# A change to a kernel

A Trainium2 kernel in raw Bass. Each change is traced through the code before it is run; then its result is given, and at the end why.

## The inputs

From the reference program:

~~~python
D_MODEL = 1024
BATCH = 1
SEQ = 256
DEPTH = 2
N_HEADS_MLA = 8
MLA_QK_NOPE = 64
MLA_QK_ROPE = 32
MLA_V = 64
MLA_Q_RANK = 768
MLA_KV_RANK = 256
MLA_QK = MLA_QK_NOPE + MLA_QK_ROPE
N_HEADS_SB = 8
SB_HEAD = 64
N_HEADS_MOBA = 8
MOBA_HEAD = 64
MOBA_BLOCK = 256
MOBA_TOPK = 3
MOBA_Q_CHUNK = 32
Q_BLOCK = 128
ROPE_THETA = 500000.0
PARTIAL_ROPE_DIM = MOBA_HEAD // 4
D_FF = 4 * D_MODEL
N_BRANCH = 3
EPS = 1e-6
NEG_INF = -1e30
W_MLA = N_HEADS_MLA * MLA_V
W_SB = N_HEADS_SB * SB_HEAD
W_MOBA = N_HEADS_MOBA * MOBA_HEAD
IN_SPLITS = (MLA_Q_RANK, MLA_KV_RANK, MLA_QK_ROPE, 3 * W_SB, 3 * W_MOBA, N_BRANCH * D_MODEL)
D_IN = sum(IN_SPLITS)
SPLIT_POINTS = [int(v) for v in np.cumsum(IN_SPLITS)[:-1]]
HEAD_DIM = 64
FOX_HEADS = 4
NSA_HEADS = 8
NSA_KV_GROUPS = 2
DIL_HEADS = 4
MIX_WIDTH = (FOX_HEADS + NSA_HEADS + DIL_HEADS) * HEAD_DIM
DIL_PATTERNS = ((128, 1), (512, 4), (2048, 16))
ROPE_DIM = HEAD_DIM // 4
CMP_BLOCK = 32
CMP_STRIDE = 16
CMP_HIDDEN = 4 * HEAD_DIM
def setup_inputs(seed=0):
    out = dict(first_inputs(seed))
    for name, value in second_inputs(seed + 1).items():
        if name != "x":
            out[name + "_2"] = value
    return out
def setup_inputs(seed=0):
    import zlib
    import numpy as np
    out = dict(_drawn_inputs(seed))
    spreads = {}
    factors = {'norm1_g': 4.941,
     'norm2_g': 2.817,
     'q_norm_g': 8.0,
     'kv_norm_g': 8.0,
     'b_nsa_gate_2': 22.605,
     'cmp_pos_k_2': 8.0,
     'conv_b_2': 5.143}
    for name, (base, spread) in spreads.items():
        noise = np.random.default_rng([zlib.crc32(name.encode()), seed]).standard_normal(out[name].shape)
        drawn = base * np.exp(spread * noise) if base else spread * noise
        out[name] = __import__('jax').numpy.asarray(drawn.astype(out[name].dtype))
    for name, factor in factors.items():
        out[name] = (out[name] * factor).astype(out[name].dtype)
    return out
~~~

## The kernel

This version passes the check below. Parts that the changes do not touch are left out, as marked.

~~~python
import contextlib
import math
import numpy as np
import concourse.bass as bass
from concourse import mybir
F32 = mybir.dt.float32
F32R = mybir.dt.float32r
I32 = mybir.dt.int32
ACT = mybir.ActivationFunctionType
ALU = mybir.AluOpType
AX = mybir.AxisListType
P = 128
S, D, DEPTH = 256, 1024, 2
T = S // P
KD = D // P
# ... lines 16 to 18 left out
HD = 64
NH = 8
NOPE, ROPE = 64, 32
QK = NOPE + ROPE
QR, KVR = 768, 256
ATT = QR + KVR + ROPE + 6 * NH * HD
# ... lines 25 to 28 left out
ATT_W = 464
UQ_W = NH * QK // 2
FOX, NSA, GRP, DIL = 4, 8, 2, 4
# ... lines 32 to 42 left out
NCMP = (S - CMP_L) // CMP_ST + 1
FF2 = 2816
CH = FF2 // P
WU = 4096
SLOTS = 3
QUARTERS = 4
# ... lines 49 to 81 left out
    after = np.where(i[None, :] > i[:, None], 0.0, NEG)
# ... lines 83 to 86 left out
        seen = ends[None, :] <= t * P + i[:, None]
        c[:, C_CMASK + t * NCMP:C_CMASK + (t + 1) * NCMP] = seen
        c[:, C_CADD + t * NCMP:C_CADD + (t + 1) * NCMP] = np.where(seen, 0.0, NEG)
    for at, rot in ((0, ROPE), (16, HD // 4), (24, HD // 4)):
# ... lines 91 to 93 left out
def two_blocks(nc, x_in, c_in, positions, w_ada, b_ada, norm1_g, norm2_g, w_in, q_norm_g, w_uq,
# ... lines 95 to 97 left out
               table, out, LAYERS1=DEPTH, LAYERS2=DEPTH):
    ctx = contextlib.ExitStack()
    with ctx:
        def sb(name, shape, dt=F32):
            return ctx.enter_context(nc.sbuf_tensor(name, shape, dt))
        def sem(name):
            return ctx.enter_context(nc.semaphore(name))
# ... lines 105 to 111 left out
        with contextlib.ExitStack() as first:
            featT, oT, kvm, pT, gates, ring = [first.enter_context(nc.sbuf_tensor(n, shape, F32)) for n, shape in shared]
        featT_r, oT_r, kvm_r, pT_r, gates_r, ring_r = [sb(n + "_r", shape, F32R) for n, shape in shared]
# ... lines 115 to 144 left out
        featF = oT[:, 0:8, :]
        featL = oT_r[:, 0:8, :]
        kvm_flat = kvm_r[:, :, :].rearrange("p t n -> p (t n)")
        high = [kvm_flat[:, 0:1024], kvm_flat[:, 1024:2048],
# ... lines 149 to 177 left out
        banks = [ctx.enter_context(nc.psum_tensor(f"bank{n}", [P, 512], F32)) for n in range(8)]
        class Tiles:
            def __init__(self, name, own):
                self.banks = own
                self.full = sem(f"{name}_full")
                self.read = sem(f"{name}_read")
        for_act = Tiles("for_act", banks[0:2])
        for_dve = Tiles("for_dve", banks[2:6])
        outputs = Tiles("outputs", banks[6:8])
# ... lines 187 to 209 left out
        part_ready = sem("part_ready")
# ... lines 211 to 216 left out
        p_ready = sem("p_ready")
        sb_log, sb_raw, sb_keep = sem("sb_log"), sem("sb_raw"), sem("sb_keep")
# ... lines 219 to 225 stand in the diff
        stick_tile0, conv_tile0 = [], []
        fox_in, fox_log, fox_lf = sem("fox_in"), sem("fox_log"), sem("fox_lf")
        nsa_in, nsa_exp = sem("nsa_in"), sem("nsa_exp")
        win_ready = sem("win_ready")
# ... lines 230 to 238 stand in the diff
            return w[n0 * P:n1 * P, c0:c1].rearrange("(k p) n -> p k n", p=P)
        def slot_view(u, k, n, of=ring):
            return of[:, u % SLOTS, 0:k * n].rearrange("p (k n) -> p k n", k=k)
        units = []
        in_2_done = []
        def plain(w, k0, k1, c0, c1, reader="pe"):
# ... lines 245 to 251 stand in the diff
                for c0, c1 in cols:
# ... lines 253 to 271 stand in the diff
                plain(w_uq[l], 0, QR // P, UQ_W * u, UQ_W * u + UQ_W)
            plain(w_ukv[l], 0, KVR // P, 0, 2 * NH * HD)
            for w in (w_o_mla, w_o_sb, w_o_moba):
                plain(w[l], 0, 4, 0, D)
# ... lines 276 to 282 stand in the diff
                split(w_ff2[l], (0, D), rows=(4 * u, 4 * u + 4), per=1)
        for l in range(LAYERS2):
            for u in range(6):
                split(w_in_2[l], (IN2_W * u, IN2_W * u + IN2_W))
            in_2_done.append(sum(it["split"] for it in units))
            for w in (cw1_k, cw1_v):
                plain(w[l], 0, 16, 0, CMP_H)
            for u in range(2):
                cols = slice(512 * u, 512 * u + 512)
                w = w_out_2[l]
                lo = FOX * HD
                lower = w[lo:lo + 4 * HD, cols].rearrange("(j p) n -> p j n", p=HD)
                upper = w[lo + 4 * HD:lo + 8 * HD, cols].rearrange("(j p) n -> p j n", p=HD)
                units.append(dict(k=KD, n=512, reader="pe", split=0, parts=[
                    (slice(0, P), slice(0, 2), slice(0, 512), rows_of(w, 0, 2, cols.start, cols.stop)),
                    (slice(0, HD), slice(2, 6), slice(0, 512), lower),
                    (slice(HD, P), slice(2, 6), slice(0, 512), upper),
                    (slice(0, P), slice(6, 8), slice(0, 512), rows_of(w, 6, 8, cols.start, cols.stop))]))
            for j in range(CH // 2):
                a0, b0 = 256 * j, FF2 + 256 * j
                split(w_up[l], (a0, a0 + 256), (b0, b0 + 256))
            for k0 in range(0, CH, 4):
                split(w_down[l], (0, D), rows=(k0, min(k0 + 4, CH)), per=1)
        loads, rests, read_by = [0] * SLOTS, [0] * SLOTS, {"pe": 0, "dve": 0}
        for u, it in enumerate(units):
            n = len(it["parts"])
            it["first"] = n // 2 if it["split"] else n
            loads[u % SLOTS] += 16 * it["first"]
            rests[u % SLOTS] += 16 * (n - it["first"])
            read_by[it["reader"]] += 1
# ... lines 313 to 329 stand in the diff
                    q += 1
        def units_for(reader):
            return iter([it for it in units if it["reader"] == reader])
        def turn(src, rows, *dst, scale=1.0):
            return dict(src=src, rows=rows, dst=dst, scale=scale)
        def cols_of(src, c0, n):
            return [src[:, t, c0:c0 + n] for t in range(T)]
# ... lines 337 to 340 left out
        def whole(n, rows=P):
            return (0, rows, flat(n))
        def job(heads, scale, chunk, mask=C_CAUS, weight=False, first=True, last=True, cmp=None):
            return dict(heads=heads, scale=scale, chunk=chunk, mask=mask, weight=weight, first=first, last=last, cmp=cmp)
        def head(q, k, v, gate=None):
            return dict(q=q, k=k, v=v, gate=gate)
        SC = 1 / math.sqrt(HD)
        mla_turns = [turn(cols_of(qmla, h * QK, QK), QK, whole(h, QK)) for h in range(NH)] + \
                    [turn([k_mla[:, t, h, :] for t in range(T)], QK, whole(NH + h, QK)) for h in range(NH)]
        mla_jobs = [job([head(flat(h)[0:QK, :], flat(NH + h)[0:QK, :], v_mla[:, :, h * HD:(h + 1) * HD])
                         for h in (2 * j, 2 * j + 1)], 1 / math.sqrt(QK), j) for j in range(NH // 2)]
        sb_turns = [turn(cols_of(proj, SB0 + j * P, P), P, *padded(2 * j), scale=SC) for j in range(4)] + \
                   [turn(cols_of(proj, SB0 + NH * HD + j * P, P), P, whole(j)) for j in range(4)]
        moba_turns = [turn(cols_of(proj, MB0 + j * P, P), P, *padded(2 * j)) for j in range(4)] + \
                     [turn(cols_of(proj, MB0 + NH * HD + j * P, P), P, whole(4 + j)) for j in range(4)]
# ... lines 356 to 358 left out
        fox_turns = [turn([faug[:, t, a, h, :] for t in range(T)], AUG, whole(FOX * a + h, AUG))
                     for a in range(2) for h in range(FOX)]
        nsa_turns = [turn([nq[:, t, j, :, :].rearrange("p g d -> p (g d)") for t in range(T)], P, *padded(2 * j))
                     for j in range(4)] + \
                    [turn(cols_of(proj2, KS, P), P, whole(8)), turn(cols_of(proj2, KW, P), P, whole(9))]
        dil_turns = [turn(cols_of(proj2, DQ + j * P, P), P, *padded(8 + 2 * j)) for j in range(2)] + \
                    [turn(cols_of(proj2, DK + j * P, P), P, whole(10 + j)) for j in range(2)]
        second_jobs = []
        for j in range(DIL // 2):
            second_jobs.append(job([head(qz[:, 8 + h, :], flat(10 + j), proj2[:, :, DV + h * HD:DV + (h + 1) * HD])
# ... lines 369 to 371 left out
        for j in range(NSA // 2):
            for br, (vb, kt) in enumerate(((VS, 8), (VW, 9))):
                second_jobs.append(job([head(qz[:, 2 * j + g, :], flat(kt), proj2[:, :, vb + g * HD:vb + (g + 1) * HD],
# ... lines 375 to 382 left out
            def more(self, s, k=1):
                key = s.name
                self.n[key] = self.n.get(key, 0) + k
                self.eng.wait_ge(s, self.n[key])
        @block.sync
        def _(sp):
# ... lines 389 to 409 left out
            for u in range(SLOTS, len(units)):
                last = units[u - SLOTS]
                sp.wait_ge(used_by[last["reader"]], last["turn"])
                load_unit(units[u])
# ... lines 414 to 426 left out
            sp.wait_ge(part_ready, LAST_PART)
            sp.dma_start(out[0].rearrange("(t p) n -> p t n", p=P), x[:, :, :]).then_inc(out_stored, 16)
            sp.wait_ge(out_stored, 16)
        x1 = PARTS1 * LAYERS1 + (4 if LAYERS1 else 0)
# ... lines 431 to 434 left out
        def _(pool):
            seen = Seen(pool)
            chain = [0]
            def link(ins):
                chain[0] += 1
                ins.then_inc(pool_chain, 1)
                pool.wait_ge(pool_chain, chain[0])
# ... lines 442 to 447 left out
            def load_rows(a, b):
                pool.dma_start(rowbc[:, 0, :], a.partition_broadcast(P)).then_inc(bc_loaded, 16)
                pool.dma_start(rowbc[:, 1, :], b.partition_broadcast(P)).then_inc(bc_loaded, 16)
# ... lines 451 to 454 left out
            def rstd_parts(need):
                for t in range(T):
                    seen.more(squares, need[t])
                    link(pool.tensor_scalar(stat[:, 4 + t:5 + t], stat[:, 2 * t:2 * t + 1], 1.0 / D, EPS, ALU.mult, ALU.add))
# ... lines 459 to 484 stand in the diff
                    n = i % NSM
# ... lines 486 to 492 left out
            pool.memset(qz[:, :, :], 0.0).then_inc(zeroed, 1)
# ... lines 494 to 537 stand in the diff
            seen = Seen(pe)
            made = {id(for_act): 0, id(for_dve): 0, id(outputs): 0}
            owed = []
            cut = iter(split_units)
            mine = units_for("pe")
            def claim(ring_):
                n = made[id(ring_)]
                made[id(ring_)] = n + 1
# ... lines 546 to 549 left out
            def mm(o, a, b, start=True, stop=True, full=None):
                ins = pe.matmul(o, a, b, start=start, stop=stop, skip_group_check=True)
                if full is not None:
                    ins.then_inc(full, 1)
# ... lines 554 to 556 left out
            def flip(o, a, full=None):
                n = a.shape[0]
                ins = pe.transpose(o, a, ident[0:n, 0:n])
                if full is not None:
                    ins.then_inc(full, 1)
                elif owed:
                    ins.then_inc(*owed.pop(0))
            def weights():
                it = next(mine)
                pe.wait_ge(w_loaded[it["slot"]], it["loaded"])
                return it["view"], it["k"], it["n"]
            def flip_features(ready, parts=False):
                for t in range(T):
                    seen.more(ready)
                    for j, r in enumerate((for_act, for_dve)):
                        b, _n = claim(r)
# ... lines 573 to 580 stand in the diff
                for r in (for_act, for_dve):
                    pe.wait_ge(r.read, made[id(r)])
            all_parts = [(t, c) for t in range(T) for c in range(0, KD, 4)]
            fresh = set()
            def features(c, tiles):
# ... lines 586 to 599 stand in the diff
                mm(o, a[0], b[0], start, False)
                mm(o, a[0], b[1], False, False)
                mm(o, a[1], b[0], False, stop, full)
            def feature_parts(c, cols):
                return featT_r[:, c, cols], featL[:, c, cols]
            def tokens_by_quarters(rings):
                get, n = next_quarters()
                open_ = [claim(r)[0] for r in rings]
                for j in range(QUARTERS):
                    w = get(j)
                    for t in range(T):
                        for kk in range(2):
                            c = 2 * j + kk
                            features(c, [t])
                            three(open_[t][:, 0:n], feature_parts(c, slice(t * P, t * P + P)), (w[0][:, kk, :], w[1][:, kk, :]),
                                  c == 0, c == KD - 1, rings[t].full if c == KD - 1 else None)
                    owed.append((quarter_used, 1))
                owed.append((w_used, 1))
            def tokens_by_tiles(r):
                get, n = next_quarters()
                for t in range(T):
                    b, _n = claim(r)
                    for j in range(QUARTERS):
                        w = get(j)
                        for kk in range(2):
                            c = 2 * j + kk
                            features(c, [t])
                            three(b[:, 0:n], feature_parts(c, slice(t * P, t * P + P)), (w[0][:, kk, :], w[1][:, kk, :]),
                                  c == 0, c == KD - 1, r.full if c == KD - 1 else None)
                        if t:
                            owed.append((quarter_used, 1))
                owed.append((w_used, 1))
            def channels(r, by_quarters):
                get, n = next_quarters()
                both = slice(0, S)
                if by_quarters:
                    open_ = [claim(r)[0] for _ in range(2)]
                    steps = [(j, (0, 1)) for j in range(QUARTERS)]
                else:
                    open_ = [None, None]
                    steps = [(j, (i,)) for i in range(2) for j in range(QUARTERS)]
                for j, tiles in steps:
                    w = get(j)
                    for i in tiles:
                        if open_[i] is None:
                            open_[i] = claim(r)[0]
                        for f in range(2):
                            cols = slice((2 * i + f) * P, (2 * i + f + 1) * P)
# ... lines 648 to 675 left out
            def linear_deep(chunks):
                owner = [for_dve, for_dve, outputs, outputs]
                open_ = [claim(r)[0] for r in owner]
                for c0 in range(0, chunks, 4):
# ... lines 680 to 685 left out
                    for i, kk in steps:
                        t, cols = i // 2, slice(i % 2 * 512, i % 2 * 512 + 512)
# ... lines 688 to 695 left out
            def turns(items):
# ... lines 697 to 703 left out
                for r in (for_act, for_dve):
                    pe.wait_ge(r.read, made[id(r)])
# ... lines 706 to 792 left out
            for l in range(LAYERS1):
# ... lines 794 to 816 left out
                pe.wait_ge(outputs.read, made[id(outputs)])
# ... lines 818 to 838 left out
            for l in range(LAYERS2):
# ... lines 840 to 852 left out
                for a, c0 in enumerate((KC, VC)):
                    for t in range(T):
                        flip(b[:, (2 * a + t) * P:(2 * a + t + 1) * P], proj2[:, t, c0:c0 + P],
                             for_dve.full if a and t else None)
# ... lines 857 to 859 left out
                ws = [weights()[0] for _ in range(2)]
                for c in range(16):
                    for a in range(2):
                        mm(b[HD * a:HD * a + GRP * NCMP, 0:CMP_H], awin[:, a, c, :], ws[a][:, c, :], c == 0, c == 15,
                           for_act.full if a and c == 15 else None)
                owed.append((w_used, 2))
# ... lines 866 to 868 left out
                def compressed(i):
                    if i == 0:
                        pe.wait_ge(for_act.read, at_act[0])
                        b, at_act[0] = claim(for_act)
                        for m in range(4):
                            flip(b[:, m * 32:m * 32 + GRP * NCMP], gel[:, m * P:(m + 1) * P], for_act.full if m == 3 else None)
                    elif i == 1:
# ... lines 876 to 881 left out
                        for g in range(GRP):
                            for c in range(2):
                                mm(b[0:NCMP, HD * (g + 1):HD * (g + 2)], hT[:, 2 + c, g * NCMP:(g + 1) * NCMP],
                                   cw2[:, l, 1, c, :], c == 0, c == 1, for_act.full if g and c else None)
                    elif i == 2:
                        pe.wait_ge(for_act.read, at_act[0])
                        for g in range(GRP):
                            b, _n = claim(for_dve)
                            for h in range(NSA // 2):
                                for t in range(T):
                                    at = (t * NSA // 2 + h) * NCMP
                                    mm(b[:, at:at + NCMP], qz[:, 2 * h + g, t * P:(t + 1) * P], kcT,
                                       full=for_dve.full if h == NSA // 2 - 1 and t else None)
                    elif i == 5:
                        seen.more(pc_out)
                        for h2 in range(NSA // 2):
                            b, at_act[0] = claim(for_act)
                            for e in range(2):
                                for t in range(T):
                                    flip(b[0:NCMP, (2 * e + t) * P:(2 * e + t + 1) * P], pc[:, t, 2 * h2 + e, :],
                                         for_act.full if e and t else None)
# ... lines 903 to 908 stand in the diff
                conv_tile0.append(made[id(for_dve)])
                for j in range(CH // 2):
                    channels(for_dve, True)
                linear_deep(CH)
        @block.scalar
        def _(act):
            seen = Seen(act)
            chain, got, sums_done = [0], [0], [0]
            def link(ins):
                chain[0] += 1
                ins.then_inc(act_chain, 1)
                act.wait_ge(act_chain, chain[0])
            def tile():
                n = got[0]
                got[0] += 1
                act.wait_ge(for_act.full, n + 1)
                return for_act.banks[n % 2]
            def read(ins):
# ... lines 927 to 932 stand in the diff
                    ins = act.activation(scratch[t][:, 0:width], src[:, t, :], ACT.Square, accum_out=stat[:, s0 + t:s0 + t + 1])
# ... lines 934 to 938 left out
            def sums_of_parts(src, order, wait=True):
                for t, hf in order:
                    if wait:
                        seen.more(part_ready)
# ... lines 943 to 954 stand in the diff
                        if shift is not None:
                            kw["bias"] = shift[:, f:f + 1]
# ... lines 957 to 962 stand in the diff
                    for i, it in enumerate(items[j:j + 2]):
                        for r0, r1, dst in it["dst"]:
                            ins = act.activation(dst[r0:r1, :], b[r0:r1, i * S:(i + 1) * S], ACT.Copy, scale=it["scale"])
                    read(ins)
            def softmax_heads(jobs, beside=None):
                for i in range(len(jobs) + 2):
                    if beside is not None:
                        beside(i)
                    if i < len(jobs):
                        for e in range(2):
                            n = (2 * i + e) % NSM
                            seen.more(s_masked)
                            for t, cols in enumerate((slice(0, P), slice(P, 3 * P))):
                                ins = act.activation(sm[:, n, cols], sm[:, n, cols], ACT.Exp, scale=jobs[i]["scale"],
# ... lines 977 to 982 left out
            def stick_heads(l):
                for i in range(NH // 2 + 1):
                    if i < NH // 2:
                        for h in (2 * i, 2 * i + 1):
                            m = stick_tile0[l] + h
                            act.wait_ge(for_dve.full, m + 1)
# ... lines 989 to 997 left out
            def columns_out(tiles, rows):
                b = tile()
                for i, m in enumerate(tiles):
                    ins = act.activation(pcol[:, m, 0:rows[i]], b[:, i * P:i * P + rows[i]], ACT.Copy)
# ... lines 1002 to 1014 left out
            if LAYERS1:
                sums_of_parts(x, IN_TURN, False)
# ... lines 1017 to 1025 stand in the diff
                    copy_out(proj[:, 0, c0:c0 + n], b[:, 0:n])
                    if l == 0 and u == LATE_AT:
                        late_parameters()
                act.wait_ge(for_act.read, got[0])
# ... lines 1030 to 1033 left out
                sums(proj[:, :, QR:QR + KVR], 16, KVR)
                for u in range(6):
# ... lines 1036 to 1041 stand in the diff
                    b = tile()
                    copy_out(qmla[:, 0, u * UQ_W:(u + 1) * UQ_W], b[:, 0:UQ_W])
                act.wait_ge(for_act.read, got[0])
                act.sem_inc(evac_act, 1)
                turns_out(mla_turns)
                softmax_heads(mla_jobs)
                turns_out(sb_turns)
# ... lines 1049 to 1056 stand in the diff
                    b = tile()
# ... lines 1058 to 1063 stand in the diff
                late_parameters()
# ... lines 1065 to 1072 stand in the diff
                act.sem_inc(evac_act, 1)
                seen.more(fox_in)
# ... lines 1075 to 1087 left out
                def compressed(i):
# ... lines 1089 to 1091 left out
                    elif i == 1:
                        b = tile()
                        act.wait_ge(zeroed, 1 + 2 * (l + 1))
                        act.activation(kcT[:, :], b[:, 0:NCMP], ACT.Copy)
# ... lines 1096 to 1099 left out
                    elif i == 5:
                        for h2 in range(NSA // 2):
# ... lines 1102 to 1112 stand in the diff
                        for hf in range(2):
                            m = conv_tile0[l] + 2 * j + hf
                            act.wait_ge(for_dve.full, m + 1)
                            b = for_dve.banks[m % 4]
                            for f in range(2):
                                ch = hf * CH + 2 * j + f
                                ins = act.activation(cv[:, j % 2, hf, f * S:(f + 1) * S], b[:, f * S:(f + 1) * S],
                                                     ACT.Identity, scale=w2c[:, ch:ch + 1], bias=bc[:, ch:ch + 1])
                            ins.then_inc(conv_base, 1)
                    if j >= 1:
# ... lines 1123 to 1128 stand in the diff
        def _(dve):
            seen = Seen(dve)
            chain = [0]
            got = {}
            def link(ins):
                chain[0] += 1
                ins.then_inc(dve_chain, 1)
                dve.wait_ge(dve_chain, chain[0])
            def tile(r):
                n = got.get(id(r), 0)
                got[id(r)] = n + 1
                dve.wait_ge(r.full, n + 1)
# ... lines 1141 to 1143 left out
            def stored(r):
                dve.wait_ge(r.read, got[id(r)])
            def scale_tokens(src=x):
                for t in range(T):
# ... lines 1148 to 1164 stand in the diff
                    if between is not None:
                        between(j)
            begun = []
            def first_quarters(n):
                if not begun:
                    begun.extend(next(cut))
                for _ in range(n):
                    split_quarter(begun.pop(0))
            def split_hidden(c0, chunks, made_by, count):
                dve.wait_ge(made_by, count)
                n = min(4, chunks - c0)
                high_, low_ = [hid_parts[:, c0 // 4 % 2, part, 0:n, :] for part in range(2)]
                src = hidT[:, c0:c0 + n, :]
                link(dve.tensor_copy(high_, src))
# ... lines 1179 to 1188 stand in the diff
                    cols = slice(t * P, (t + 1) * P)
                    b = tile(for_dve)
                    for f in range(4, 8):
                        src, dst = b[:, (f - 4) * P:(f - 3) * P], out_[:, f, cols]
                        if gain is None:
                            src, dst = b[:, :].rearrange("p (c s) -> p c s", c=4), out_[:, 4:8, cols]
# ... lines 1195 to 1198 left out
                        else:
                            ins = dve.tensor_scalar(dst, src, gain[:, f:f + 1], shift[:, f:f + 1], ALU.mult, ALU.add)
# ... lines 1201 to 1207 stand in the diff
                    b = tile(for_dve)
                    for i, it in enumerate(items[j:j + 2]):
# ... lines 1210 to 1213 left out
            def ada_rows(u):
                it, acc = next(ada_units), ada[:, u % 2, :]
                def step(j):
                    if j == 0:
                        dve.wait_ge(w_loaded[it["slot"]], it["loaded"])
# ... lines 1219 to 1228 left out
            def modulation_out(l, u):
# ... lines 1230 to 1235 left out
                at = 16 * (v // 3) + 8 * (v % 3) + 4 * hf
                link(dve.tensor_tensor(mod[:, at:at + 4], b[:, 0:4], pcol[:, l, 24 + 4 * u:28 + 4 * u], ALU.add))
                dve.sem_inc(for_dve.read, 1)
                if v % 3 == 1:
                    g = pcol[:, l, 8 * (v // 3) + 4 * hf:8 * (v // 3) + 4 * hf + 4]
                    link(dve.scalar_tensor_tensor(out=mod[:, at:at + 4], in0=mod[:, at:at + 4], scalar=1.0, in1=g,
# ... lines 1242 to 1350 left out
            for l in range(LAYERS1):
# ... lines 1352 to 1370 left out
                for u in range(9):
# ... lines 1372 to 1375 left out
                    c0 = u * ATT_W
# ... lines 1377 to 1428 left out
                dve.wait_ge(outputs.read, got[id(outputs)])
# ... lines 1430 to 1452 left out
                def add_gated(g, order):
                    for k, (r, t, hf) in enumerate(order):
                        b = tile(r)
                        cols = slice(hf * 512, hf * 512 + 512)
# ... lines 1457 to 1459 left out
                        dve.tensor_tensor(x[:, t, cols], x[:, t, cols], tm, ALU.add).then_inc(part_ready, 1)
                    dve.wait_ge(part_ready, PARTS1 * l + 4 * g + 4)
# ... lines 1462 to 1479 left out
            if LAYERS1:
                seen.more(bc_loaded, 16)
                for t in range(T):
                    seen.more(rstd_ready)
                    for hf in range(2):
                        cols = slice(hf * 512, hf * 512 + 512)
                        dve.scalar_tensor_tensor(out=x[:, t, cols], in0=x[:, t, cols], scalar=stat[:, 8 + t:9 + t],
                                                 in1=rowbc[:, 0, cols], op0=ALU.mult, op1=ALU.mult).then_inc(part_ready, 1)
                dve.wait_ge(part_ready, x1)
# ... lines 1489 to 1493 left out
            parts = [x1]
            for l in range(LAYERS2):
# ... lines 1496 to 1541 left out
                dve.scalar_tensor_tensor(out=fox[:, 2, :], in0=fox[:, 0, :], scalar=0.0, in1=fox[:, 1, :],
                                         op0=ALU.min, op1=ALU.subtract).then_inc(fox_lf, 1)
# ... lines 1544 to 1551 left out
                for g in range(GRP):
                    rows = slice(HD * g, HD * g + HD)
# ... lines 1554 to 1570 left out
                def compressed(i):
# ... lines 1572 to 1575 left out
                    if i == 2:
# ... lines 1577 to 1586 left out
                        dve.tensor_tensor(pc, pc, wide_of(pcs), ALU.subtract).then_inc(pc_in, 1)
# ... lines 1588 to 1596 left out
                def norm_parts(order):
                    for r, t, hf in order:
                        b = tile(r)
                        dve.tensor_copy(wide[:, t, hf * 512:hf * 512 + 512], b[:, :]).then_inc(part_ready, 1)
                        parts[0] += 1
                        dve.wait_ge(part_ready, parts[0])
                        dve.sem_inc(r.read, 1)
                def add_normed(g):
                    if g == 0:
                        seen.more(bc_loaded, 32)
                    for t in range(T):
                        seen.more(rstd_ready)
                        for hf in range(2):
                            cols = slice(hf * 512, hf * 512 + 512)
# ... lines 1611 to 1613 left out
                            dve.tensor_tensor(x[:, t, cols], x[:, t, cols], wide[:, t, cols], ALU.add).then_inc(part_ready, 1)
                            parts[0] += 1
                    dve.wait_ge(part_ready, parts[0])
# ... lines 1617 to 1659 left out
def kernel(**inputs):
# ... lines 1661 to 1664 left out
    for name in NAMES:
        a = np.ascontiguousarray(inputs[name])
        arrays[f"in_{name}"] = a
        args.append(nc.dram_tensor(f"in_{name}", a.shape, mybir.dt.from_np(a.dtype), kind="ExternalInput").ap())
    table = constants()
    arrays["table"] = table
    args.append(nc.dram_tensor("table", table.shape, F32, kind="ExternalInput").ap())
    args.append(nc.dram_tensor("out_0", (1, S, D), F32, kind="ExternalOutput").ap())
# ... lines 1673 to 1675 left out
~~~

## The check

Each version is built for the chip and then run in the instruction-level simulator with its race detector on. The run must end, and the outputs must be finite and agree with the reference within bounds. A version can fail by a data race, a semaphore race, a deadlock, NaN or inf, wrong values, a read of memory that it has not written, or a refusal by the build. The simulator fills memory that was never written with NaN and refuses most reads of bytes that still belong to an earlier tile. The race detector takes semaphore waits and drains, with what follows from them, as order. Queue order serves between TensorE's matmuls and transposes, except in the row-tile case below; on another engine it does not order a compute instruction's write after an earlier compute instruction's read, whatever the distance. It also counts as data races, when nothing orders them, two engines on one PSUM bank and 32-partition quadrant, reads included; two matmuls from different row tiles of one tiling mode into one bank and quadrant; and two Pool instructions in which different Q7 cores both read or both write the same 16 partitions, the cores being counted from each operand's start partition. A wait on an engine's compute instruction covers its earlier compute instructions. Most reads of SBUF or PSUM bytes last written under another tensor's name are refused, padding included.

## Change 1, to the kernel above

~~~diff
--- before.py
+++ after.py
@@ -219,7 +219,7 @@
         sb_total, sb_masked, sb_ready = sem("sb_total"), sem("sb_masked"), sem("sb_ready")
         evac_dve = sem("evac_dve")
         conv_done = sem("conv_done")
-        feature_tiles = []
+        attention_out = []
         hid_split = sem("hid_split")
         in_2_tile0 = []
         hid_tile0 = []
@@ -230,9 +230,9 @@
         pc_in, pc_exp, pc_out = sem("pc_in"), sem("pc_exp"), sem("pc_out")
         quarter_used = sem("quarter_used")
         high_ready = sem("high_ready")
-        low_dve, low_pool = sem("low_dve"), sem("low_pool")
+        low_ready = sem("low_ready")
         feat_high = sem("feat_high")
-        feat_dve, feat_pool = sem("feat_dve"), sem("feat_pool")
+        feat_first, feat_last = sem("feat_first"), sem("feat_last")
         conv_base, silu_in, silu_out = sem("conv_base"), sem("silu_in"), sem("silu_out")
         PARTS1, PARTS2 = 8, 16
         def rows_of(w, n0, n1, c0, c1):
@@ -245,7 +245,7 @@
             k, n = k1 - k0, c1 - c0
             units.append(dict(k=k, n=n, reader=reader, split=0,
                               parts=[(slice(0, P), slice(0, k), slice(0, n), rows_of(w, k0, k1, c0, c1))]))
-        def split(w, *cols, rows=(0, KD), per=2, owners=("dve", "pool", "dve", "pool")):
+        def split(w, *cols, rows=(0, KD), per=2):
             parts, k = [], rows[1] - rows[0]
             for k0 in (0, k // 2):
                 at = 0
@@ -253,19 +253,17 @@
                     parts.append((slice(0, P), slice(k0, k0 + k // 2), slice(at, at + c1 - c0),
                                   rows_of(w, rows[0] + k0, rows[0] + k0 + k // 2, c0, c1)))
                     at += c1 - c0
-            units.append(dict(k=k, n=at, reader="pe", split=k // per, per=per, parts=parts, owners=owners))
+            units.append(dict(k=k, n=at, reader="pe", split=k // per, per=per, parts=parts))
         def ada_unit(l, u):
             plain(w_ada[l], 0, KD, 512 * u, 512 * u + 512, "dve")
         ADA_LATE = {0: 4, 2: 5, 4: 6, 6: 7, 8: 8, 10: 9, 12: 10, 13: 11}
-        BESIDE_ADA = dict(owners=("dve", "pool", "pool", "pool"))
         for l in range(LAYERS1):
             if l == 0:
                 for u in range(4):
                     ada_unit(l, u)
             for u in range(15):
                 c0 = u * ATT_W if u < 9 else ATT + 512 * (u - 9)
-                split(w_in[l], (c0, min(c0 + ATT_W, ATT) if u < 9 else c0 + 512),
-                      **(BESIDE_ADA if u - 1 in ADA_LATE else {}))
+                split(w_in[l], (c0, min(c0 + ATT_W, ATT) if u < 9 else c0 + 512))
                 if u in ADA_LATE:
                     ada_unit(l, ADA_LATE[u])
             for u in range(2):
@@ -276,7 +274,7 @@
             for u in range(2):
                 split(w_out[l], (512 * u, 512 * u + 512))
             for u in range(8):
-                split(w_ff1[l], (512 * u, 512 * u + 512), **(BESIDE_ADA if l + 1 < LAYERS1 and 1 <= u <= 4 else {}))
+                split(w_ff1[l], (512 * u, 512 * u + 512))
                 if l + 1 < LAYERS1 and u < 4:
                     ada_unit(l + 1, u)
             for u in range(8):
@@ -313,17 +311,15 @@
             it.update(slot=u % SLOTS, loaded=loads[u % SLOTS], rest=rests[u % SLOTS], turn=read_by[it["reader"]],
                       view=slot_view(u, it["k"], it["n"]), view_r=slot_view(u, it["k"], it["n"], ring_r))
         used_by = {"pe": w_used, "dve": ada_used}
-        split_units, lows, q = [], {"dve": 0, "pool": 0}, 0
+        split_units, q = [], 0
         for it in units:
             if it["split"]:
                 quarters = []
                 split_units.append(quarters)
                 for j in range(it["split"]):
-                    owner = it["owners"][j]
-                    lows[owner] += 1
                     n, per = it["n"], it["per"]
                     quarters.append(dict(
-                        q=q, owner=owner, turn=lows[owner],
+                        q=q, turn=q + 1,
                         loaded=(w_loaded[it["slot"]], it["loaded"]) if j < it["split"] // 2 else (w_rest[it["slot"]], it["rest"]),
                         raw=it["view"][:, per * j:per * j + per, :], low=it["view_r"][:, per * j:per * j + per, :],
                         high=high[q % QUARTERS][:, 0:per * n].rearrange("p (k n) -> p k n", k=per)))
@@ -459,26 +455,6 @@
                     link(pool.tensor_scalar(stat[:, 6 + t:7 + t], stat[:, 2 * t + 1:2 * t + 2], 1.0 / D, stat[:, 4 + t:5 + t],
                                             ALU.mult, ALU.add))
                     pool.tensor_tensor(stat[:, 8 + t:9 + t], stat[:, 6 + t:7 + t], half[:, 0:1], ALU.pow).then_inc(rstd_ready, 1)
-            cut = iter(split_units)
-            def low_part(it):
-                seen.more(high_ready)
-                pool.tensor_tensor(it["low"], it["raw"], it["high"].bitcast(F32), ALU.subtract).then_inc(low_pool, 1)
-            def begin():
-                unit = next(cut)
-                low_part(unit[1])
-                low_features()
-                low_part(unit[3])
-            def low_parts(units_):
-                for _ in range(units_):
-                    for it in next(cut):
-                        if it["owner"] == "pool":
-                            low_part(it)
-            def low_features():
-                for t in range(T):
-                    cols = slice(t * P, (t + 1) * P)
-                    seen.more(feat_high)
-                    pool.tensor_tensor(featL[:, 0:4, cols], featF[:, 0:4, cols], featT_r[:, 0:4, cols].bitcast(F32),
-                                       ALU.subtract).then_inc(feat_pool, 1)
             def softmax_heads(jobs):
                 for i in range(2 * len(jobs)):
                     seen.more(weights_ready)
@@ -494,44 +470,33 @@
             IN_TURN, BY_HALVES = (2, 2), (3, 1)
             for l in range(LAYERS1):
                 rstd_parts(IN_TURN)
-                begin()
                 if l:
                     pool.wait_ge(part_ready, PARTS1 * l)
                 load_rows(b_ada[l, 2 * D:3 * D], b_ada[l, 5 * D:6 * D])
-                low_parts(9)
                 rstd(12, QR)
                 rstd(16, KVR)
-                low_parts(5)
                 softmax_heads(mla_jobs)
                 for h in range(NH):
                     seen.more(sb_raw)
                     diagonal(sm[:, h % NSM, :], sb_keep)
                 softmax_heads(moba_jobs)
-                begin()
-                low_parts(1)
                 rstd_parts(BY_HALVES)
-                begin()
                 if l == LAYERS1 - 1:
+                    pool.wait_ge(part_ready, PARTS1 * l + 4)
                     pool.dma_start(rowbc[:, 0, :], final_norm_g.partition_broadcast(P)).then_inc(bc_loaded, 16)
-                low_parts(7 + 8)
             if LAYERS1:
                 rstd_parts(IN_TURN)
             for l in range(LAYERS2):
                 rstd_parts(IN_TURN)
-                begin()
                 if x1 + l:
                     pool.wait_ge(part_ready, x1 + PARTS2 * l)
+                load_rows(attn_post[l], ffn_post[l])
+                pool.wait_ge(quarter_used, in_2_done[l])
                 pool.memset(vcm, 0.0).then_inc(zeroed, 1)
-                load_rows(attn_post[l], ffn_post[l])
-                low_parts(5)
-                pool.wait_ge(quarter_used, in_2_done[l])
                 pool.memset(pcT, 0.0).then_inc(zeroed, 1)
                 softmax_heads(second_jobs)
-                low_parts(1)
                 rstd_parts(BY_HALVES)
                 rstd_parts(IN_TURN)
-                low_features()
-                low_parts(CH // 2 - 1 + (CH + 3) // 4)
                 rstd_parts(IN_TURN)
         @block.tensor
         def _(pe):
@@ -573,8 +538,6 @@
                         for c in range(4):
                             f = 4 * j + c
                             flip(b[:, c * P:(c + 1) * P], wide[:, t, f * P:(f + 1) * P], r.full if c == 3 else None)
-                    if parts:
-                        feature_tiles.append(made[id(for_act)])
                 if parts:
                     fresh.update(all_parts)
                     return
@@ -586,14 +549,14 @@
                 for t in tiles:
                     if (t, c - c % 4) in fresh:
                         fresh.discard((t, c - c % 4))
-                        seen.more(feat_dve if c >= 4 else feat_pool)
+                        seen.more(feat_last if c >= 4 else feat_first)
             def next_quarters():
                 unit = next(cut)
                 waited = set()
                 def get(j):
                     if j not in waited:
                         waited.add(j)
-                        pe.wait_ge(low_dve if unit[j]["owner"] == "dve" else low_pool, unit[j]["turn"])
+                        pe.wait_ge(low_ready, unit[j]["turn"])
                     return unit[j]["high"], unit[j]["low"]
                 return get, next(mine)["n"]
             def three(o, a, b, start, stop, full=None):
@@ -903,6 +866,7 @@
                     elif i == 7:
                         pe.wait_ge(for_act.read, at_act[0])
                 softmax_heads(second_jobs, compressed)
+                attention_out.append(made[id(outputs)])
                 pe.wait_ge(outputs.read, made[id(outputs)])
                 linear_dve(2, oT, 512)
                 flip_features(scaled, True)
@@ -927,6 +891,14 @@
                 ins.then_inc(for_act.read, 1)
             def copy_out(dst, src):
                 read(act.activation(dst, src, ACT.Copy))
+            cut = iter([it for unit in split_units for it in unit])
+            def highs(n):
+                for _ in range(n):
+                    it = next(cut)
+                    if it["q"] >= QUARTERS:
+                        act.wait_ge(quarter_used, it["q"] - QUARTERS + 1)
+                    act.wait_ge(*it["loaded"])
+                    act.activation(it["high"], it["raw"], ACT.Copy).then_inc(high_ready, 1)
             scratch = [sm[:, :, :].rearrange("p b n -> p (b n)")[:, t * D:(t + 1) * D] for t in range(T)]
             def sums(src, s0, width):
                 for t in range(T):
@@ -943,12 +915,18 @@
                     act.activation(scratch[t][:, hf * 512:hf * 512 + 512], src[:, t, hf * 512:hf * 512 + 512], ACT.Square,
                                    accum_out=stat[:, 2 * t + hf:2 * t + hf + 1]).then_inc(squares, 1)
                     sums_done[0] += 1
+            def high_features(t):
+                cols = slice(t * P, (t + 1) * P)
+                act.wait_ge(for_act.read, got[0])
+                act.activation(featT_r[:, 0:4, cols], featF[:, 0:4, cols], ACT.Copy).then_inc(feat_high, 1)
             def features_out(gain=None, shift=None, parts=False):
                 dst = featF if parts else featT
                 for t in range(T):
                     b = tile()
                     if gain is None:
                         copy_out(dst[:, 0:4, t * P:(t + 1) * P], b[:, :].rearrange("p (c s) -> p c s", c=4))
+                        if parts:
+                            high_features(t)
                         continue
                     for f in range(4):
                         kw = dict(scale=gain[:, f:f + 1])
@@ -957,6 +935,8 @@
                         ins = act.activation(dst[:, f, t * P:(t + 1) * P], b[:, f * P:(f + 1) * P],
                                              ACT.Identity if shift is not None else ACT.Copy, **kw)
                     read(ins)
+                    if parts:
+                        high_features(t)
             def turns_out(items):
                 for j in range(0, len(items), 4):
                     b = tile()
@@ -1017,9 +997,11 @@
             for l in range(LAYERS1):
                 if l:
                     sums_of_parts(x, IN_TURN)
+                highs(4)
                 seen.more(evac_dve)
                 features_out(mod[:, 8:16], mod[:, 0:8], True)
                 for u in range(9):
+                    highs(4)
                     b = tile()
                     c0 = u * ATT_W
                     n = min(ATT_W, ATT - c0)
@@ -1036,6 +1018,8 @@
                     for t in range(T):
                         b = tile()
                         read(act.activation(gates[:, t, u * 512:u * 512 + 512], b[:, :], ACT.Sigmoid))
+                        if t == 0 and u < 5:
+                            highs(4)
                 act.preload_act_table_set("natural_log_exp_and_others")
                 features_out(pcol[:, l, 16:24])
                 for u in range(2):
@@ -1049,8 +1033,11 @@
                 stick_heads(l)
                 turns_out(moba_turns)
                 softmax_heads(moba_jobs)
+                highs(2)
                 features_out(parts=True)
+                highs(6)
                 sums_of_parts(x, BY_HALVES)
+                highs(4)
                 seen.more(evac_dve)
                 features_out(mod[:, 24:32], mod[:, 16:24], True)
                 for u in range(16):
@@ -1058,6 +1045,9 @@
                     dst = hidT[:, 2 * u:2 * u + 2, :].rearrange("p c s -> p (c s)")
                     link(act.activation(dst, b[:, :], ACT.Relu))
                     read(act.activation(dst, dst, ACT.Square))
+                    if u % 2 == 0:
+                        highs(4)
+                highs(4 * 7)
             if LAYERS1:
                 sums_of_parts(x, IN_TURN)
             else:
@@ -1065,8 +1055,11 @@
                 act.preload_act_table_set("natural_log_exp_and_others")
             for l in range(LAYERS2):
                 sums_of_parts(x, IN_TURN, bool(l or LAYERS1))
+                highs(4)
                 features_out(pcol[:, 2 + l, 88:96], parts=True)
                 for u in range(6):
+                    if u < 5:
+                        highs(4)
                     b = tile()
                     copy_out(proj2[:, 0, u * IN2_W:(u + 1) * IN2_W], b[:, 0:IN2_W])
                 act.wait_ge(for_act.read, got[0])
@@ -1102,11 +1095,15 @@
                             b = tile()
                             copy_out(pcT[0:NCMP, 2 * h2:2 * h2 + 2, :], b[0:NCMP, :].rearrange("p (h s) -> p h s", s=S))
                 softmax_heads(second_jobs, compressed)
+                act.wait_ge(outputs.full, attention_out[l])
+                highs(4)
                 sums_of_parts(wide, BY_HALVES)
                 sums_of_parts(x, IN_TURN)
                 features_out(pcol[:, 2 + l, 96:104], parts=True)
                 w2c, bc = pcol[:, 4 + l, 0:44], pcol[:, 4 + l, 44:88]
                 for j in range(CH // 2 + 1):
+                    if j < CH // 2 - 1:
+                        highs(4)
                     if j < CH // 2:
                         if j >= 2:
                             seen.more(conv_done)
@@ -1123,6 +1120,9 @@
                         seen.more(silu_in)
                         a = cv[:, (j - 1) % 2, 0, :]
                         act.activation(a, a, ACT.Silu).then_inc(silu_out, 1)
+                    if j == CH // 2 - 1:
+                        highs(4)
+                highs(CH - 4)
                 seen.more(conv_done, 2)
                 sums_of_parts(wide, IN_TURN)
         @block.vector
@@ -1148,17 +1148,9 @@
                     seen.more(rstd_ready)
                     dve.tensor_scalar(wide[:, t, :], src[:, t, :], stat[:, 8 + t:9 + t], None, ALU.mult).then_inc(scaled, 1)
             cut = iter(split_units)
-            split_features = iter(feature_tiles)
             def split_quarter(it):
-                if it["q"] >= QUARTERS:
-                    dve.wait_ge(quarter_used, it["q"] - QUARTERS + 1)
-                dve.wait_ge(*it["loaded"])
-                ins = dve.tensor_copy(it["high"], it["raw"])
-                if it["owner"] == "pool":
-                    ins.then_inc(high_ready, 1)
-                    return
-                link(ins)
-                dve.tensor_tensor(it["low"], it["raw"], it["high"].bitcast(F32), ALU.subtract).then_inc(low_dve, 1)
+                dve.wait_ge(high_ready, it["turn"])
+                dve.tensor_tensor(it["low"], it["raw"], it["high"].bitcast(F32), ALU.subtract).then_inc(low_ready, 1)
             def split_unit(between=None):
                 for j, it in enumerate(next(cut)):
                     split_quarter(it)
@@ -1179,10 +1171,12 @@
                 dve.tensor_tensor(low_, src, high_.bitcast(F32), ALU.subtract).then_inc(hid_split, 1)
             def split_tokens(t):
                 cols = slice(t * P, (t + 1) * P)
-                dve.tensor_copy(featT_r[:, 0:4, cols], featF[:, 0:4, cols]).then_inc(feat_high, 1)
                 link(dve.tensor_copy(featT_r[:, 4:8, cols], featF[:, 4:8, cols]))
+                seen.more(feat_high)
+                dve.tensor_tensor(featL[:, 0:4, cols], featF[:, 0:4, cols], featT_r[:, 0:4, cols].bitcast(F32),
+                                  ALU.subtract).then_inc(feat_first, 1)
                 dve.tensor_tensor(featL[:, 4:8, cols], featF[:, 4:8, cols], featT_r[:, 4:8, cols].bitcast(F32),
-                                  ALU.subtract).then_inc(feat_dve, 1)
+                                  ALU.subtract).then_inc(feat_last, 1)
             def features_out(gain=None, shift=None, parts=False):
                 out_ = featF if parts else featT
                 for t in range(T):
@@ -1201,7 +1195,6 @@
                     read(for_dve, ins)
                     if parts:
                         stored(for_dve)
-                        dve.wait_ge(for_act.read, next(split_features))
                         split_tokens(t)
             def turns_out(items):
                 for j in range(2, len(items), 4):
~~~

### Trace

1. Hunks in order.
- `feature_tiles` goes; `attention_out` comes.
- `low_dve`/`low_pool` become `low_ready`; `feat_dve`/`feat_pool` become `feat_first`/`feat_last`.
- `split` loses owners; a quarter's `turn` is `q + 1`.
- Pool loses every low part. A `part_ready` wait precedes the final-norm row load; `memset(vcm)` moves behind `quarter_used`.
- PE waits on the new names and records `attention_out`.
- ScalarE gains `highs(n)` and `high_features(t)`, placed through both loops.
- Of the quarter and feature splitting VectorE keeps only the subtractions, plus the 4:8 feature copy.

2. Do the `highs` counts match the quarters? In `LAYERS1`, `split` yields 15 + 2 + 8 + 8 = 33 units of 4 quarters (ff2: k=4, per=1, 4 quarters), 132 in all. ScalarE issues 4, 9×4, 5×4, 2, 6, 4, 8×4 and 4*7: 4+36+20+2+6+4+32+28 = 132. In `LAYERS2`: w_in_2 has 24, w_up 44, and w_down five units of 4 plus one of 2, 22; total 90. ScalarE issues 4, 5×4, 4, 10×4, 4 and `CH - 4` = 18: 90. The counts agree.

3. Can the buffer `high[q % 4]` be overwritten early? High q waits for `quarter_used >= q - 3`. PE posts that only after its matmuls on quarter q-4, and PE itself waited for `low_ready >= q - 3`, so VectorE's read of the buffer is finished too. For q=4 the wait is 1; for q=131 it is 128. The low part is written over `raw` only after `high_ready >= q + 1`, which ScalarE's activation posts on completion. Each semaphore has one incrementing engine, and VectorE walks the same `split_units` order. No race here.

4. `quarter_used` is posted through `owed`, on a later PE instruction without `full`. Does ScalarE block on one that needs ScalarE? Attention projection, u=0: unit 1's last high needs `quarter_used >= 4`, posted by unit 1's first matmul. That matmul needs `low_ready >= 5`, whose high waits only for `quarter_used >= 1`, and for_act tile 3 counted from the first feature tile, hence `read >= 2` in that count, given by the feature tiles. At u=1 unit 2 claims tile 4 in that count and needs `read >= 3`, given at the end of u=0. At u=8 in layer 1, unit 9's claim of tile 11 needs 10 reads: 2 + 8; in layer 0 the `late_parameters` tile adds one to each. Closed.

5. Gates: `highs(4)` follows the read of tile t=0. `tokens_by_tiles` posts quarters only in t=1. In layer 1's count unit 10's first tile is 13 and needs read 12, just given by unit 9's t=0 tile. The last gate has no next unit and `u < 5` skips it. Closed.

6. w_out: `highs(2)` takes q=60, 61, waiting for 57 and 58, both gate quarters. Those buffers are the two printed kvm slices; MLA's PE reads precede the moba scores. The other two buffers are defined in left-out lines; their highs come after both feature tiles. The w_out tiles are consumed by `add_gated`, so `highs(6)` does not starve them. ff1's first highs come after `sums_of_parts(x, BY_HALVES)`; hence squares, rstd and `scaled` can complete and PE's next flip posts the owed increment.

7. ff1: at u=0 `highs(4)` stands after reading one tile. Under the False mode of `channels`, the next unit's first claim needs just that tile. Under True with for_act it would need two tiles and hang. The PE call is left out. At u=14 the ff2_0 highs need ff1_7's last quarter, posted by `linear_deep`'s first matmul; hidden chunks 0 to 3 come from u=0 and 1, already produced.

8. Layer changes: `sums_of_parts(x, IN_TURN)` precedes `highs(4)`, so the flip that posts the owed quarter is reachable. It stays reachable after w_down's two-quarter unit, since q is global.

9. Second FFN: at j, highs for up_(j+1) wait for PE's first matmul there. Its two for_dve claims need the banks of up_(j-1), for which `conv_base` was posted in the previous trip. At j=10 highs come after conv 10 and silu 9; q3 needs `linear_deep`'s first matmul, hence hidden chunk 0, from j=0 and 1. Does VectorE split hidden chunk 0 before waiting for silu 10? That loop is left out; nothing printed shows a cycle. The former VectorE copy of that q3 had the same `quarter_used` wait, but this does not settle its position relative to silu 10.

10. Features: ScalarE writes featF, waits `for_act.read >= got[0]`, then copies to `featT_r[:, 0:4]` and posts `feat_high`. VectorE links its own copy, waits one more `feat_high`, subtracts and posts `feat_first`, then `feat_last`. PE takes one of each per t. ScalarE's tile wait follows a PE flip issued after the previous PE reads of featT_r; per the Trainium skill's TensorE page matmuls start and complete in program order. Copy is a function the Trainium skill's ScalarE page puts in every table set, and the operands are SBUF.

11. Pool: the final-norm load waits for `PARTS1 * l + 4` = 12 at l=1: 8 from layer 0 plus 4 attention additions, which follow the last readers of the attention gate row. `load_rows` in `LAYERS2` follows `x1 + 16*l`; x1 = 20 covers the final norm's read. The vcm memset now waits for `in_2_done`; its increment rides on the next PE instruction, and `zeroed` still gains two per layer, matching `1 + 2 * (l + 1)`.

12. `attention_out`: PE's block is built before ScalarE's, so the list is filled. The wait on `outputs.full` covers PE's attention reads before the w_up highs. w_up's first load needs cw1_v, three units back, used well before.

13. Forecast: no printed line gives a certain fault. The riskiest new access is ScalarE's write of `it["high"]`, closed by `act.wait_ge(quarter_used, it["q"] - QUARTERS + 1)` with PE's earlier `low_ready` wait. What remains is a hang from the order of left-out VectorE or PE lines, or an alias of the last two high buffers. A pass is the likelier result.

Verdict before the run: it passes the check (chance of passing: 75 in 100).

### Result

The version passed the check. It also gave the right result on a Trainium2 chip.

## Why change 1 passed

A near version deadlocked:

~~~text
DeadlockException: Deadlock detected!
simulate(): machine quiescent with 21 timeline(s) still parked — deadlock:
  core 0 I-13173: parked on SemWait { wait: SyncWait { sync_type: semaphore, id: 161, ant_name: Some("quarter_used"), wait_mode: sem_ge_imm, wait_value: Some(332), wait_reg: None }, receive_overhead_ns: 4 }
  core 0 I-17030: parked on SemWait { wait: SyncWait { sync_type: semaphore, id: 167, ant_name: Some("conv_base"), wait_mode: sem_ge_imm, wait_value: Some(21), wait_reg: None }, receive_overhead_ns: 7 }
[cut]
~~~

From that version to this one:

~~~diff
--- before.py
+++ after.py
@@ -1103,6 +1103,7 @@
                 w2c, bc = pcol[:, 4 + l, 0:44], pcol[:, 4 + l, 44:88]
                 for j in range(CH // 2 + 1):
+                    if j < CH // 2 - 1:
+                        highs(4)
                     if j < CH // 2:
-                        highs(4)
                         if j >= 2:
                             seen.more(conv_done)
@@ -1120,4 +1121,6 @@
                         a = cv[:, (j - 1) % 2, 0, :]
                         act.activation(a, a, ACT.Silu).then_inc(silu_out, 1)
+                    if j == CH // 2 - 1:
+                        highs(4)
                 highs(CH - 4)
                 seen.more(conv_done, 2)
~~~

The place most easily broken is the last trip pair of the second FFN, where ScalarE both makes highs and feeds `conv_base`. Quarters count 132 per first-stack layer, so `LAYERS2` starts at q=264. Layer 0 there has 24 for w_in_2 and 44 for w_up, so w_down starts at q=332. Its fourth high, q=335, waits for `quarter_used >= 335 - 4 + 1 = 332`, which w_up's last quarter supplies only when it rides on a later PE matmul, in `linear_deep`.

In the near version `highs(4)` stood under `if j < CH // 2:` ahead of the convolution. At j=10 ScalarE parked there before posting the eleventh pair. The message shows both ends: `quarter_used` at 332, and `conv_base` at 21, that is 2 × 10 + 1, waited for by VectorE. Likely PE was waiting for VectorE's split work; that record is cut.

This version guards with `if j < CH // 2 - 1:` and issues the w_down highs under `if j == CH // 2 - 1:`, after `ins.then_inc(conv_base, 1)` and the silu of j=9. ScalarE has then posted what VectorE needs. The rule comes from the code and the message: an in-order engine must post what its partner needs before blocking on that partner's result.

The trace in hindsight. The forecast was right. Step 9 decided it: "At j=10 highs come after conv 10 and silu 9", with q3 needing `linear_deep`'s first matmul. That is the order the near version lacked. Step 9 left open whether VectorE reaches hidden chunk 0 before silu 10; the run shows no cycle there. Step 7 left open the left-out `channels` mode for ff1, and step 6 the two unprinted high buffers; the passing check found no fault in either. Steps 4, 6, 7 and 9 rested partly on left-out lines.

To carry over. When buffer-filling work moves onto an engine that also feeds a pipeline, check the last trip, where the next unit belongs to another phase: before waiting for a buffer which only that next phase releases, the engine must post the pipeline output that this release depends on.
